# A change to a kernel

A Trainium2 kernel in Tile. Each change is traced through the code before it is run; then its result is given, and at the end why.

## The inputs

From the reference program:

~~~python
D_MODEL = 1024
BATCH = 1
SEQ = 512
DEPTH = 1
N_HEADS = 8
HEAD_DIM = 64
D_ATT = N_HEADS * HEAD_DIM
IDX_HEADS = 8
IDX_DIM = 32
TOPK_MAX = 256
Q_BLOCK = 128
D_RNN = 1024
RNN_BLOCKS = 16
RNN_BW = D_RNN // RNN_BLOCKS
CONV_W = 4
LRU_C = 8.0
D_FF = 2816
EPS = 1e-6
SPLITS = (D_ATT, HEAD_DIM, HEAD_DIM, IDX_HEADS * IDX_DIM, IDX_DIM, IDX_HEADS,
          D_RNN, D_RNN, D_MODEL, D_MODEL)
N_IN = sum(SPLITS)
kernel_name = "hybrid_dsa_rglru_macaron"
_drawn_inputs = setup_inputs
def setup_inputs(seed: int = 0) -> dict:
    key = jax.random.key(seed)
    ks = jax.random.split(key, 24)
    f32 = jnp.float32
    def w(k, shape, fan_in):
        return jax.random.normal(k, shape, f32) * (fan_in ** -0.5)
    def gain(k, shape):
        return 1.0 + 0.01 * jax.random.normal(k, shape, f32)
    u = jax.random.uniform(ks[13], (DEPTH, D_RNN), f32, minval=0.9, maxval=0.999)
    a0 = u ** (1.0 / LRU_C)
    lam = jnp.log(a0) - jnp.log1p(-a0)
    return {
        "x": jax.random.normal(ks[0], (BATCH, SEQ, D_MODEL), f32),
        "ffn1_norm": gain(ks[1], (DEPTH, D_MODEL)),
        "ffn1_wg": w(ks[2], (DEPTH, D_MODEL, D_FF), D_MODEL),
        "ffn1_wu": w(ks[3], (DEPTH, D_MODEL, D_FF), D_MODEL),
        "ffn1_wd": w(ks[4], (DEPTH, D_FF, D_MODEL), D_FF),
        "mix_norm": gain(ks[5], (DEPTH, D_MODEL)),
        "w_in": w(ks[6], (DEPTH, D_MODEL, N_IN), D_MODEL),
        "conv_w": w(ks[7], (DEPTH, CONV_W, D_RNN), CONV_W),
        "conv_b": 0.01 * jax.random.normal(ks[8], (DEPTH, D_RNN), f32),
        "rg_wa": w(ks[9], (DEPTH, RNN_BLOCKS, RNN_BW, RNN_BW), RNN_BW),
        "rg_ba": 0.01 * jax.random.normal(ks[10], (DEPTH, D_RNN), f32),
        "rg_wx": w(ks[11], (DEPTH, RNN_BLOCKS, RNN_BW, RNN_BW), RNN_BW),
        "rg_bx": 0.01 * jax.random.normal(ks[12], (DEPTH, D_RNN), f32),
        "rg_lam": lam,
        "w_att_proj": w(ks[14], (DEPTH, D_ATT, D_MODEL), D_ATT),
        "w_rnn_proj": w(ks[15], (DEPTH, D_RNN, D_MODEL), D_RNN),
        "w_out": w(ks[16], (DEPTH, D_MODEL, D_MODEL), D_MODEL),
        "ffn2_norm": gain(ks[17], (DEPTH, D_MODEL)),
        "ffn2_wg": w(ks[18], (DEPTH, D_MODEL, D_FF), D_MODEL),
        "ffn2_wu": w(ks[19], (DEPTH, D_MODEL, D_FF), D_MODEL),
        "ffn2_wd": w(ks[20], (DEPTH, D_FF, D_MODEL), D_FF),
        "final_norm": gain(ks[21], (D_MODEL,)),
    }
def setup_inputs(seed=0):
    import zlib
    import numpy as np
    out = dict(_drawn_inputs(seed))
    spreads = {}
    factors = {'ffn1_norm': 8.0,
     'mix_norm': 7.183,
     'conv_b': 12.101,
     'rg_ba': 64.0,
     'rg_bx': 64.0,
     'ffn2_norm': 55.463,
     'final_norm': 30.109}
    for name, (base, spread) in spreads.items():
        noise = np.random.default_rng([zlib.crc32(name.encode()), seed]).standard_normal(out[name].shape)
        drawn = base * np.exp(spread * noise) if base else spread * noise
        out[name] = __import__('jax').numpy.asarray(drawn.astype(out[name].dtype))
    for name, factor in factors.items():
        out[name] = (out[name] * factor).astype(out[name].dtype)
    return out
~~~

## The kernel

This version passes the check below. Parts that the changes do not touch are left out, as marked.

~~~python
from contextlib import ExitStack
import numpy as np
import concourse.bass as bass
import concourse.tile as tile
from concourse import mybir
from concourse._compat import with_exitstack
from concourse.masks import make_identity
F32 = mybir.dt.float32
F32R = mybir.dt.float32r
AF = mybir.ActivationFunctionType
ALU = mybir.AluOpType
P = 128
S = 512
D = 1024
KD = D // P
DFF = 2816
KF = DFF // P
NH = 8
HD = 64
TOPK = 128
QB = 128
NQ = S // QB
EPS = 1e-6
NEG = -3.0e38
TAKEN = -3.4e38
SPLIT = -3.2e38
ENGINES = {mybir.EngineType.PE, mybir.EngineType.DVE, mybir.EngineType.Activation, mybir.EngineType.Pool, mybir.EngineType.SP}
CHUNKS = ((0, 7), (7, 14), (14, 22))
EARLY, LATE, SLACK, HEADS = 0.3, 1.0, 1.5, 4
AHEAD = 3
SLACKI = 2.5
GROUP = 2
AS = 3
SLOTS = 60
RAWS = 3
QLAG = 10.0
WARM = 8
HS = S // 2
LEAD = 4
APART = 10
DIRECT = 4
ORDER = """
# ... lines 43 to 47 left out
V_CW, V_CB, V_BA, V_BX, V_LAM = 32, 64, 72, 80, 88
NV = 96
class Plan:
    HOP = {"PE": 0.2, "DVE": 0.12, "ACT": 0.12, "POOL": 0.15, "SP": 0.0, "DMA": 0.0}
    SAME = 0.08
    def __init__(self):
        self.clear()
    def clear(self):
        self.time = dict.fromkeys(("PE", "DVE", "ACT", "POOL", "SP", "DMA"), 0.0)
        self.ready, self.read, self.writer, self.table = {}, {}, {}, None
        self.live = {}
    def rewind(self):
        self.time = dict.fromkeys(self.time, 0.0)
        self.ready, self.read, self.writer = {}, {}, {}
    def seen(self, name, by):
        writer = self.writer.get(name)
        if writer is None:
            return -1.0
        return self.ready[name] + ((0.0 if by == "PE" else self.SAME) if writer == by else self.HOP[writer])
    def engine(self, which, engine):
        return Planned(self, which, engine)
    def add(self, which, cost, outs, ins):
        start = self.time[which]
        for i in ins:
            start = max(start, self.seen(i.name, which))
        for o in outs:
            start = max(start, self.ready.get(o.name, -1.0), self.read.get(o.name, -1.0))
        end = self.time[which] = start + cost
        for i in ins:
            self.read[i.name] = max(end, self.read.get(i.name, 0.0))
        for o in outs:
            self.ready[o.name], self.writer[o.name] = end, which
    def copy(self, out, src):
        size = int(np.prod(out.shape)) * 4
        self.add("SP", 0.65, (), (src,))
        if out.shape[0] == P:
            for n in (self.ready, self.read):
                self.time["SP"] = max(self.time["SP"], n.get(out.name, 0.0))
        self.time["DMA"] = max(self.time["DMA"], self.time["SP"]) + size / 3.4e5
        self.writer[out.name] = "DMA"
        self.ready[out.name] = self.read[src.name] = self.time["DMA"] + (3.0 if out.shape[0] == P else QLAG)
    def take(self, tag, tile):
        self.live.setdefault(tag, {})[tile.name] = False
        return tile
    def drop(self, *tiles):
        for held in self.live.values():
            for t in tiles:
                if t.name in held:
                    held[t.name] = True
    def free(self, tag, bufs):
        held, now = self.live.setdefault(tag, {}), self.time["PE"]
        for n in [n for n, dropped in held.items() if dropped and self.read.get(n, 0.0) + 0.2 < now]:
            del held[n]
        return bufs - len(held)
class Planned:
    TABLES = {"Exp": "exp", "Tanh": "exp", "Silu": "silu", "Sqrt": "sqrt", "Sigmoid": "sigmoid"}
    def __init__(self, plan, which, engine):
        self.plan, self.which, self.engine = plan, which, engine
# ... lines 106 to 130 left out
    def dma_start(self, out, src, **kw):
        self.plan.copy(out, src)
        return self.engine.dma_start(out, src, **kw)
    def __getattr__(self, name):
        call = getattr(self.engine, name)
        def emit(*args, **kw):
            given = list(args) + list(kw.values())
            aps = [a for a in given if hasattr(a, "space")]
            outs = aps[:1] + ([kw["accum_out"]] if "accum_out" in kw else [])
            if name == "tensor_tensor_reduce":
                outs.append(args[-1])
            self.plan.add(self.which, self.cost(name, aps, given, "accum_out" in kw), outs, aps[1:])
            return call(*args, **kw)
        return emit
@with_exitstack
def hybrid_kernel(ctx, tc, xt, vec, w1u, w1d, wm, wki, wrg, watt, wrnn, wout, w2u, w2d, both):
# ... lines 147 to 150 left out
    V, A = plan.engine("DVE", nc.vector), plan.engine("ACT", nc.scalar)
    G, T = plan.engine("POOL", nc.gpsimd), plan.engine("PE", nc.tensor)
    Q = plan.engine("SP", nc.sync)
    const = ctx.enter_context(tc.tile_pool(name="const", bufs=1))
    resid = ctx.enter_context(tc.tile_pool(name="resid", bufs=1))
    big = ctx.enter_context(tc.tile_pool(name="big", bufs=SLOTS))
    ptp = ctx.enter_context(tc.tile_pool(name="ptp", bufs=1))
    raw = ctx.enter_context(tc.tile_pool(name="raw", bufs=RAWS))
    wsp = ctx.enter_context(tc.tile_pool(name="wsp", bufs=3))
    tmp = ctx.enter_context(tc.tile_pool(name="tmp", bufs=4))
    patt = ctx.enter_context(tc.tile_pool(name="patt", bufs=3))
    small = ctx.enter_context(tc.tile_pool(name="small", bufs=4))
    psp = ctx.enter_context(tc.tile_pool(name="psp", bufs=4, space=bass.MemoryType.PSUM))
# ... lines 164 to 166 left out
    def nm(s):
        cnt[0] += 1
        return f"{s}_{cnt[0]}"
    def slot(dt=F32, name="s"):
        return plan.take("slot", big.tile([P, S], dt, tag="slot", name=nm(name)))
    def work(name="t", cols=S):
        return plan.take("tmp", tmp.tile([P, cols], F32, tag="tmp", name=nm(name)))
    def awork(name="a"):
        return patt.tile([P, S], F32, tag="att", name=nm(name))
    def psum(tag="mm"):
        return psp.tile([P, S], F32, tag=tag, name=nm(tag))
    def psaux():
        return psum("aux")
    vt = const.tile([P, NV], F32, name="vt")
    x = [resid.tile([P, S], F32, name=f"x{k}") for k in range(KD)]
    ident = const.tile([P, P], F32, name="ident")
    mean = const.tile([P, P], F32, name="mean")
    epst = const.tile([P, 1], F32, name="epst")
    acc = resid.tile([P, S], F32, name="acc")
    rstd = resid.tile([P, S], F32, name="rstd")
    def col(base, k):
        return vt[:, base + k:base + k + 1]
    WMAX = KD * P
    def wtiles(cols):
        r = raw.tile([P, WMAX], F32, tag="raw", name=nm("wr"))[:, :cols]
        h = wsp.tile([P, WMAX], F32R, tag="wh", name=nm("wh"))[:, :cols]
        l = wsp.tile([P, WMAX], F32R, tag="wl", name=nm("wl"))[:, :cols]
        return r, h, l
    def wsplit(r, h, l):
        A.activation(h, r, AF.Copy)
        V.tensor_sub(l, r, f(h))
    def wload(src, cols):
        r, h, l = wtiles(cols)
        Q.dma_start(r, src)
        wsplit(r, h, l)
        return h, l
    def mm3(ps, w, c, y, start, stop):
        h, l = w
        yh, yl = y
        T.matmul(ps, h[:, c], yh, start=start, stop=False)
        T.matmul(ps, h[:, c], yl, start=False, stop=False)
        T.matmul(ps, l[:, c], yh, start=False, stop=stop)
    def gemm(ps, w, ys, ks, first=True, last=True, m=P, since=0, upto=None):
        n = len(ks)
        for i, k in list(enumerate(ks))[since:upto]:
            mm3(ps, w, slice(i * m, (i + 1) * m), ys[k], first and i == 0, last and i == n - 1)
    def split(src, h, l):
        A.activation(h, src, AF.Copy)
        V.tensor_sub(l, src, f(h))
    def square(k, sq, E):
        if E is A:
            A.activation(sq, x[k], AF.Square)
        else:
            E.tensor_mul(sq, x[k], x[k])
    def norm_sum(k):
        if k == 0:
            square(k, acc, A)
        else:
            sq = work("sq")
            square(k, sq, A)
            V.tensor_add(acc, acc, sq)
            plan.drop(sq)
    def norm_tile(k, g, sums=True):
        if sums:
            norm_sum(k)
        yh, yl = slot(F32R, "yh"), slot(F32R, "yl")
        A.activation(yh, x[k], AF.Copy, scale=col(g, k))
        V.scalar_tensor_tensor(yl, x[k], col(g, k), f(yh), op0=ALU.mult, op1=ALU.subtract)
        return yh, yl
    def waits(which, *tiles, aux=0, att=0, slots=0, key=None, mm=0, tmps=0):
        return which, tiles, aux, att, slots, key, mm, tmps
    def norm_steps(*sums, blocks=range(NQ)):
        pc, n = psaux(), len(blocks)
        for i, a in enumerate(sums):
            if i:
                yield waits("PE", a)
            for j, b in enumerate(blocks):
                T.matmul(pc[:, j * QB:(j + 1) * QB], a[:, b * QB:(b + 1) * QB], mean, start=i + j == 0,
                         stop=i == len(sums) - 1 and j == n - 1)
        yield waits("ACT", pc)
        sd = small.tile([P, NQ], F32, tag="st", name=nm("sd"))[:, :n]
        A.activation(sd, pc.rearrange("p (b c) -> p b c", c=QB)[:, :n, 0], AF.Sqrt, bias=epst)
        yield waits("DVE", sd)
        rs = small.tile([P, NQ], F32, tag="m8", name=nm("rs"))[:, :n]
        V.reciprocal(rs, sd)
        yield waits("PE", rs)
        pb = psaux()[:, :n * QB]
        for j in range(n):
            T.transpose(pb[:, j * QB:(j + 1) * QB], rs[:, j:j + 1].to_broadcast([P, P]), ident)
        yield waits("ACT", pb)
        A.activation(rstd[:, blocks[0] * QB:(blocks[-1] + 1) * QB], pb, AF.Copy)
    def norm_rest(steps):
        for _ in steps:
            pass
    lo, hi = slice(0, HS), slice(HS, S)
    def moving_operands(g):
        moving.update((n, []) for n in ("n11", "b21", "t2", "t1", "r", "q", "n22"))
        held = []
        for k in ("pth", "ptl"):
            t = ptp.tile([P, NQ * S], F32R, tag=k, name=nm("cm"))
            held.extend(t[:, i * S:(i + 1) * S] for i in range(NQ))
        def rounded(name, src, sign=1.0):
            o = held.pop(0) if len(held) else slot(F32R, "cm")
            moving[name].append(o)
            A.activation(o[:, lo], src, AF.Copy, scale=sign)
            return o, src
        def moved(name, src, soon=False):
            o, _ = rounded(name, src)
            if soon:
                V.tensor_sub(o[:, hi], src, f(o[:, lo]))
                return
            A.activation(o[:, hi], src, AF.Copy, scale=-1.0)
            G.dma_start(o[:, hi], src, accum_op=ALU.add)
        def negated(o, src):
            V.scalar_tensor_tensor(o[:, hi], src, -1.0, f(o[:, lo]), op0=ALU.mult, op1=ALU.subtract)
# ... lines 282 to 304 left out
    def ffn_act(pg, pu):
        tg, tu = work("tg"), slot(F32, "h")
        V.tensor_mul(tg, pg, rstd)
        A.activation(tg, tg, AF.Silu)
        V.tensor_mul(tu, pu, rstd)
        V.tensor_mul(tu, tu, tg)
        return tu
    def ffn_up(y, wu, n0, hs, g, waiting=(), given=()):
        H = KD // 2 * P
        f0 = n0 + DIRECT
        count = KF - f0
        ws = []
        direct = [(n, j) for n in range(n0, f0) for j in range(2)]
        raws, split_, sums, gates = list(given), [], [], []
        def fetch():
            if len(raws) < len(direct):
                r = raw.tile([P, WMAX], F32, tag="raw", name=nm("wr"))
                Q.dma_start(r, wu[direct[len(raws)]])
                raws.append(r)
        def prepare_direct():
            r = raws[len(split_)]
            h, l = (wsp.tile([P, WMAX], F32R, tag=t, name=nm(t)) for t in ("wh", "wl"))
            split_.append((h, l))
            A.activation(h, r, AF.Copy)
            yield
            V.tensor_sub(l, r, f(h))
        def results_direct(d):
            n, j = direct[d]
            if j == 0:
                gates.append(work("tg"))
                V.tensor_mul(gates[-1], sums[d], rstd)
                A.activation(gates[-1], gates[-1], AF.Silu)
                yield
            else:
# ... lines 339 to 341 left out
                V.tensor_mul(h, h, gates.pop())
                hs.append(h)
        def together(*steps):
            steps = list(steps)
            while steps:
                for i in list(steps):
                    try:
                        next(i)
                    except StopIteration:
                        steps.remove(i)
        class W:
            pass
        def load(w):
# ... lines 355 to 357 left out
            o.x = raw.tile([P, WMAX], F32, tag="raw", name=nm("wr"))
# ... lines 359 to 363 left out
            Q.dma_start(o.a22, v[:, H:])
            ws.append(o)
            yield
            G.dma_start(o.s1, v[:, H:], accum_op=ALU.add)
# ... lines 368 to 375 left out
        def prepare(i):
            p, w = stream[i]
            o = ws[w]
            if i % 2 == 0:
                units.append([wsp.tile([P, WMAX], F32R, tag=t, name=nm(t)) for t in ("wh", "wl")])
# ... lines 381 to 389 left out
        def products(i):
            p, w = stream[i]
            o = ws[w]
            if p == 1:
                o.beta = psum("mm")
            elif p == 2:
                o.p2 = psum("aux")
            elif p == 5:
                o.gamma = psum("aux")
            acc_ = {2: lambda: o.p2, 5: lambda: o.gamma, 3: lambda: o.gamma}.get(p, lambda: o.beta)()[:, lo]
            h, l = (t[:, i % 2 * H:(i % 2 + 1) * H] for t in units[i // 2])
            starts, opens = p in (1, 2, 5), dict(skip_group_check=p not in (1, 2, 5))
            for j in range(KD // 2):
                c = slice(j * P, (j + 1) * P)
                m = moving[{1: "n11", 2: "b21", 6: "t2", 5: "t1", 7: "r", 4: "q", 3: "n22"}[p]][j]
                T.matmul(acc_, h[:, c], m[:, lo], start=starts and j == 0, stop=False, **opens)
                T.matmul(acc_, h[:, c], m[:, hi], start=False, stop=False, **opens)
                T.matmul(acc_, l[:, c], m[:, lo], start=False, stop=j == KD // 2 - 1, **opens)
        def results(i):
            p, w = stream[i]
            o = ws[w]
            if p == 1:
                o.t1, o.t2 = (work("tg"), work("tg")) if o.j == 0 else (awork("tu"), awork("tu"))
                A.activation(o.t1[:, lo], o.beta[:, lo], AF.Copy)
            elif p == 2:
# ... lines 415 to 417 left out
            elif p == 7:
                A.activation(o.t2[:, hi], o.beta[:, lo], AF.Copy)
                V.tensor_add(o.t2[:, hi], o.gamma[:, lo], o.t2[:, hi])
                if o.j:
                    o.h2 = slot(F32, "h")
                    V.tensor_mul(o.h2[:, hi], o.t2[:, hi], ws[w - 1].t2[:, hi])
                else:
                    A.activation(o.t2[:, hi], o.t2[:, hi], AF.Silu)
            elif p == 4:
                if o.j:
                    V.tensor_mul(o.h2[:, lo], o.beta[:, lo], ws[w - 1].t2[:, lo])
                else:
                    A.activation(o.t2[:, lo], o.beta[:, lo], AF.Silu)
            elif p == 3:
                V.scalar_tensor_tensor(o.t1[:, hi], o.gamma[:, lo], -1.0, o.t1[:, hi], op0=ALU.mult, op1=ALU.subtract)
                if o.j:
                    o.h1 = slot(F32, "h")
                    V.tensor_mul(o.h1, o.t1, ws[w - 1].t1)
                    hs.extend((o.h1, o.h2))
                else:
                    A.activation(o.t1, o.t1, AF.Silu)
        with tc.manual_schedule(engines=ENGINES):
# ... lines 440 to 443 left out
            for d, (n, j) in enumerate(direct):
                sums.append(psum(("aux", "mm")[n % 2]))
                if d == 1:
                    norm_rest(norm)
                    hs.extend(ffn_act(*p) for p in waiting)
                gemm(sums[d], split_[d], y, range(KD), last=False, upto=KD // 2)
                steps = [results_direct(d - 1)] if d else []
                if d + 2 < len(direct):
# ... lines 452 to 460 left out
                if d in (4, 6):
                    load_ = load(len(ws))
                if d >= 4:
                    next(load_, None)
# ... lines 465 to 471 left out
            for i in range(len(stream)):
# ... lines 473 to 479 left out
                else:
                    halve(hs, f0 + i + LEAD - len(stream))
                if i % 14 == 12 and i // 14 < f0:
                    halve(hs, i // 14)
                if i % 7 == 1 and len(ws) < count:
                    load_ = load(len(ws))
                next(load_, None)
            results(len(stream) - 1)
    def halve(hs, n):
        if type(hs[n]) is not tuple:
            hh, hl = slot(F32R, "hh"), slot(F32R, "hl")
            split(hs[n], hh, hl)
            hs[n] = hh, hl
    def ffn_down(hs, wd, done, tiles=KD):
        for n in range(tiles):
            po = psum(("mm", "aux")[n % 2])
            if n == 0:
                ws = [wload(wd[n, :, a * P:b * P], (b - a) * P) for a, b in CHUNKS[:2]]
                for k in range(CHUNKS[0][1]):
                    halve(hs, k)
                for i, (a, b) in enumerate(CHUNKS):
                    gemm(po, ws[i], hs, range(a, b), first=a == 0, last=b == KF)
                    if i == 0:
                        a, b = CHUNKS[2]
                        for k in range(CHUNKS[1][0], CHUNKS[1][1]):
                            halve(hs, k)
                        ws.append(wload(wd[n, :, a * P:b * P], (b - a) * P))
                        for k in range(a, b):
                            halve(hs, k)
            else:
                for a, b in CHUNKS:
                    w = wload(wd[n, :, a * P:b * P], (b - a) * P)
                    gemm(po, w, hs, range(a, b), first=a == 0, last=b == KF)
            V.scalar_tensor_tensor(x[n], po, 0.5, x[n], op0=ALU.mult, op1=ALU.add)
            done(n)
    V.memset(mean, 1.0 / D)
# ... lines 516 to 518 left out
    for _ in range(WARM):
        T.matmul(idle_ps[:, :P], mean, mean, start=True, stop=True)
    WS = [wtiles(KD * P) for _ in range(3)]
    WP = [psum() for _ in range(3)]
# ... lines 523 to 525 left out
    warm = small.tile([P, 1], F32, tag="st", name="warm")
    A.activation(warm, epst, AF.Silu)
    CH = 2
    for k in range(KD):
        if k:
            Q.dma_start(x[k], xt[k])
        if k % CH == 0:
            c = slice(k * P, (k + CH) * P)
            for i in range(3):
                Q.dma_start(WS[i][0][:, c], wsrc[i][:, c])
    AH = [ptp.tile([P, NQ * S], F32, tag=k, name=nm("ahead")) for k in ("pth", "ptl")]
    AH = [t[:, i * WMAX:(i + 1) * WMAX] for t in AH for i in range(2)]
    for r, src in zip(AH, (w1u[1, 1], w1u[2, 0], w1u[2, 1], w1u[3, 0])):
        Q.dma_start(r, src)
    def given(r):
        h, l = (wsp.tile([P, WMAX], F32R, tag=t, name=nm(t)) for t in ("wh", "wl"))
        wsplit(r, h, l)
        return h, l
    y = []
    for k in range(KD):
        y.append(norm_tile(k, V_G1, False))
        if k % CH == 0:
            c = slice(k * P, (k + CH) * P)
            for r, h, l in WS:
                wsplit(r[:, c], h[:, c], l[:, c])
        for i in range(3):
            mm3(WP[i], WS[i][1:], slice(k * P, (k + 1) * P), y[k], k == 0, k == KD - 1)
    pu, w = psum(), given(AH[0])
    for k in range(KD):
        norm_sum(k)
    gemm(pu, w, y, range(KD))
    hs = []
    ffn_up(y, w1u, 2, hs, V_G1, ((WP[0], WP[1]), (WP[2], pu)), AH[1:])
    zt = slot(F32, "zt")
    z, e, s_, s2 = (zt[:, 8 * i:8 * i + 8] for i in range(4))
    cc = const.tile([P, 8], F32, name="cc")
# ... lines 562 to 578 left out
    y = []
    ffn_down(hs, w1d, lambda n: y.append(norm_tile(n, V_GM)))
    rgw = {}
    def gate_weights(t):
        yield waits("PE", slots=2)
        r, w = slot(F32, "gr")[:, :2 * P], slot(F32R, "gw")
        h, l = w[:, :2 * P], w[:, 2 * P:]
        Q.dma_start(r, wrg[t])
        yield waits("ACT", r)
        A.activation(h, r, AF.Copy)
        yield waits("DVE", h)
        V.tensor_sub(l, r, f(h))
        plan.drop(r)
        rgw[t] = h, l
# ... lines 593 to 597 left out
    def aux():
        return plan.take("aux", psaux())
    def main():
        return plan.take("mm", psum())
    def att(name):
        return plan.take("att", awork(name))
    def due(item, slack=None):
        if item[0] is None:
            return True
        which, tiles, na, nt, ns, key, nm, nw = item[0]
        now = plan.time["PE"]
# ... lines 609 to 619 left out
    def advance(items, item):
        try:
            item[0] = next(item[1])
            return True
        except StopIteration:
            items.remove(item)
            return False
    found = []
    def masks():
# ... lines 629 to 635 left out
        for n in range(len(steps) + 4):
# ... lines 637 to 665 left out
            if n < len(steps):
# ... lines 667 to 669 left out
                pl = pls[qb, h] = aux()
                T.matmul(pl[:, :nk], QI[h][:, qb * QB:(qb + 1) * QB], KI[:, :nk], start=True, stop=True)
                if n == len(steps) - 1:
                    plan.drop(KI)
                    ready.add("index")
    def top_keys():
        for _ in range(1, NQ):
# ... lines 677 to 681 left out
            for r in range(TOPK // 8):
                m8 = small.tile([P, 8], F32, tag="m8", name=nm("m8"))
# ... lines 684 to 689 left out
    def head(qb, half, j, out, before):
        am = AM[qb]
        nk = (qb + 1) * QB
        nw = max(nk, 2 * QB)
        qs = slice(qb * QB, (qb + 1) * QB)
        h = half * 4 + j
        KH, KL = KV
        vvv = VV[0].rearrange("p (b c) -> p b c", c=P)
        yield waits("PE", QS[h], KL, aux=1)
        sc = aux()
        T.matmul(sc[:, :nw], QS[h][:, qs], KH[:, :nw], start=True, stop=False)
        T.matmul(sc[:, :nw], QS[h][:, qs], KL[:, :nw], start=False, stop=True)
        yield waits("DVE", sc, am, att=1)
        pm = att("pm")
        st = small.tile([P, 4], F32, tag="st", name=nm("st"))
# ... lines 705 to 725 left out
        if not out:
            out["n"] = 0
            for k in ("pth", "ptl"):
                out[k] = ptp.tile([P, NQ * S], F32R, tag=k, name=nm(k)).rearrange("p (b c) -> p b c", c=S)
        pth, ptl = out["pth"], out["ptl"]
        c = slice(j * QB, (j + 1) * QB)
        p3 = pt[:, :nk].rearrange("p (b c) -> p b c", c=QB)
        A.activation(pth[:, :qb + 1, c], p3, AF.Copy)
# ... lines 734 to 739 left out
        yield waits("PE", ptl, aux=1)
        po = aux()
        for b in range(qb + 1):
            T.matmul(po, vvv[:, b, :], pth[:, b, :], start=b == 0, stop=False)
            T.matmul(po, vvv[:, b, :], ptl[:, b, :], start=False, stop=b == qb)
        if qb == NQ - 1 and half:
            plan.drop(VV[0])
        yield waits("ACT", po, att=1)
        ready.add((qb, half))
        lo = att("lo")
        A.activation(lo[0:64, :], po[64:128, :], AF.Copy)
        yield waits("DVE", lo)
        v4 = lambda ap: ap[0:64, :].rearrange("p (r s c) -> p r s c", r=2, s=2)
        for r in range(2):
            for s in range(2):
                V.tensor_add(ATT[half * 2 + r][s * 64:(s + 1) * 64, qs], v4(po)[:, r, s, :], v4(lo)[:, r, s, :])
        plan.drop(po, lo)
    todo = [(qb, half, j) for qb in range(NQ) for half in range(2) for j in range(4)]
    outs = {}
    active = [[None, masks(), 0, SLACKI]]
    def tick():
        for item in list(follow):
            while due(item) and advance(follow, item):
                pass
        moved = True
        while moved:
            moved = False
# ... lines 767 to 775 left out
    def idle():
        plan.time["PE"] += 3 * S / 2.4e3
        idles.append(1)
        assert len(idles) < 500, [(i[0], i[1]) for i in follow + active]
        tick()
    idles = []
    jobs, lasts = [], {}
    def dense(src, n, ys, then, m=P):
        jobs.append((src, n, ys, then, m))
    def run_jobs():
        raws, ws, begun = [], [], []
        def fetch():
            if len(raws) < len(jobs):
                src, n, _, _, m = jobs[len(raws)][:5]
                t = wtiles(KD * P)
                Q.dma_start(t[0][:, :n * m], src)
                raws.append(t)
        def begin():
            if len(begun) < len(jobs):
                n, m = jobs[len(begun)][1], jobs[len(begun)][4]
                r, h, l = raws[len(begun)]
                if m == P:
                    A.activation(h[:, :n * P], r[:, :n * P], AF.Copy)
                else:
                    v = lambda t, w: t[:, :n * w].rearrange("p (k c) -> p k c", c=w)
                    rv, hv = v(r, m), v(h, P)
                    A.activation(hv[:, :, 0:m], rv, AF.Copy)
                    A.activation(hv[:, :, m:64], rv[:, :, 0:64 - m], AF.Copy)
                begun.append((r, h, l))
        def prepare():
            if len(ws) < len(begun):
                n, m = jobs[len(ws)][1], jobs[len(ws)][4]
                r, h, l = begun[len(ws)]
                if m == P:
                    V.tensor_sub(l[:, :n * P], r[:, :n * P], f(h[:, :n * P]))
                else:
                    v = lambda t, w: t[:, :n * w].rearrange("p (k c) -> p k c", c=w)
                    rv, hv = v(r, m), v(h, P)
                    V.tensor_sub(hv[:, :, 64:64 + m], rv, f(hv[:, :, 0:m]))
                ws.append((h, l))
        for n in range(RAWS):
            fetch()
# ... lines 818 to 823 left out
        for i, (src, n, ys, then, m, *starts) in enumerate(jobs):
# ... lines 825 to 828 left out
            for k in range(n):
                if m == P:
                    mm3(ps, ws[i], slice(k * P, (k + 1) * P), ys[k], k == 0, k == n - 1)
                else:
                    if k:
                        T.matmul(ps[:m, :], ws[i][0][:, k * P:k * P + m], ys[k][1], start=False, stop=False)
                    T.matmul(ps[:64 + m, :], ws[i][0][:, k * P:k * P + 64 + m], ys[k][0], start=k == 0, stop=k == n - 1)
                    if not k:
                        T.matmul(ps[:m, :], ws[i][0][:, k * P:k * P + m], ys[k][1], start=False, stop=False)
                if k == 1:
                    begin()
# ... lines 840 to 842 left out
                if k == n - 1:
                    ws[i] = None
                    for pair in lasts.get(i, ()):
                        plan.drop(*pair)
# ... lines 847 to 850 left out
    wi = const.tile([P, NQ * 8], F32, name="wi")
    KI = slot(F32R, "KI")
    QI = []
    for k in ("pth", "ptl"):
        q = ptp.tile([P, NQ * S], F32R, tag=k, name=nm("QI"))
        QI.extend(q[:, j * S:(j + 1) * S] for j in range(4))
    KV, VV, QS = [], [], []
    gates, ATT, rnn, hrec, RN, SGR, SGA, M, MS, y2 = [], [], [], [], [], [], [], [], [], []
    YN = []
    def index_key(ps):
        yield waits("DVE", rstd, key="norm", tmps=2)
        kw, kl = work("kw"), work("kl")
        V.tensor_mul(kl[:40, :], ps[64:104, :], rstd[64:104, :])
        V.tensor_mul(kw[:40, :], ps[:40, :], rstd[:40, :])
# ... lines 865 to 878 left out
    def index_query(t):
        def then(ps):
            yield waits("DVE", rstd, key="norm", tmps=1)
            qf = work("qf")
            V.tensor_mul(qf, ps, rstd)
            plan.drop(ps)
# ... lines 885 to 899 left out
    def normalize():
# ... lines 901 to 903 left out
        for k in range(KD):
            yield waits("DVE", rstd, tmps=1)
            t = work("yf")
            V.scalar_tensor_tensor(t, x[k], col(V_GM, k), rstd, op0=ALU.mult, op1=ALU.mult)
            yield waits("ACT", t, slots=2)
# ... lines 909 to 914 left out
    def key_value(ps):
        yield waits("DVE", ps, rstd, key="norm", tmps=1)
        kv = work("kv")
        V.tensor_mul(kv, ps, rstd)
        plan.drop(ps)
        yield waits("PE", kv, aux=1, slots=3)
        KH, KL = slot(F32R, "KH"), slot(F32R, "KL")
# ... lines 922 to 924 left out
        for b in range(NQ):
            T.transpose(pv[:, b * 64:(b + 1) * 64], kv[64:128, b * QB:(b + 1) * QB], ident[64:128, 64:128])
        for o in (slice(0, 64), slice(64, 128)):
            A.activation(KH[o, :], kv[0:64, :], AF.Copy)
        yield waits("ACT", pv)
        vvv = VV[0].rearrange("p (b c) -> p b c", c=P)
        pvv = pv[:, :4 * 64].rearrange("p (b c) -> p b c", c=64)
        A.activation(vvv[:, :, 0:64], pvv, AF.Copy)
        for o in (slice(0, 64), slice(64, 128)):
            V.tensor_sub(KL[o, :], kv[0:64, :], f(KH[0:64, :]))
        plan.drop(kv)
# ... lines 936 to 938 left out
    def query(t):
        def then(ps):
            yield waits("ACT", ps, slots=2)
            QS.extend(slot(F32R, "QS") for _ in range(2))
            o = (slice(0, 64), slice(64, 128))
            for j in range(2):
                A.activation(QS[2 * t + j][o[j], :], ps[o[j], :], AF.Copy, scale=-1.0)
# ... lines 946 to 952 left out
                for _ in range(4):
                    ATT.append(slot(F32, "ATT"))
                ready.add("QS")
        return then
    def recurrent(t):
        def then(ps):
            yield waits("ACT", ps, slots=1)
            xc = slot(F32, "xc")
            A.activation(xc, ps, AF.Identity, scale=col(V_CW + 24, t), bias=col(V_CB, t))
            yield waits("DVE", xc)
            for j in range(3):
                V.scalar_tensor_tensor(xc[:, 3 - j:], ps[:, :S - 3 + j], col(V_CW + 8 * j, t), xc[:, 3 - j:],
                                       op0=ALU.mult, op1=ALU.add)
            plan.drop(ps)
            yield waits("ACT", xc, slots=2)
            xh, xl = slot(F32R, "xh"), slot(F32R, "xl")
            A.activation(xh, xc, AF.Copy)
            yield waits("DVE", xh)
            V.tensor_sub(xl, xc, f(xh))
            while t not in rgw:
                yield waits("SP")
            yield waits("PE", xl, rgw[t][1], mm=2)
            w, pgs = rgw.pop(t), []
            for b in range(2):
                pgs.append(main())
                mm3(pgs[b], w, slice(b * P, (b + 1) * P), (xh, xl), True, True)
            plan.drop(w[0], xh, xl)
            yield waits("ACT", *pgs, slots=2)
            r, i = slot(F32, "r"), slot(F32, "i")
            A.activation(i, pgs[1], AF.Tanh, scale=0.5, bias=hb[:, t:t + 1])
            fn = AF.Identity if t % GROUP < GROUP - 1 else AF.Sigmoid
            A.activation(r, pgs[0], fn, bias=col(V_BA, t))
            plan.drop(*pgs)
            yield waits("DVE", i)
            V.scalar_tensor_tensor(i, i, 1.0, xc, op0=ALU.add, op1=ALU.mult)
            plan.drop(xc)
            gates.append((t, r, i))
            if t % GROUP < GROUP - 1:
                return
            group = gates[:]
            gates.clear()
            for _, r, _ in group[:-1]:
                A.activation(r, r, AF.Sigmoid)
            ths = []
            for t_, r, _ in group:
                yield waits("ACT", r, slots=1, tmps=1)
                c = cc[:, t_:t_ + 1]
                th = slot(F32, "th")
                A.activation(th, r, AF.Tanh, scale=c)
                A.activation(r, r, AF.Exp, scale=c)
                a2 = work("a2")
                A.activation(a2, r, AF.Square)
                yield waits("DVE", a2)
                V.scalar_tensor_tensor(th, a2, 1.0, th, op0=ALU.add, op1=ALU.mult)
                plan.drop(a2)
                ths.append(th)
            yield waits("ACT", th)
            for th in ths:
                A.activation(th, th, AF.Sqrt, scale=-1.0)
            for th, (_, r, i) in zip(ths, group):
                yield waits("DVE", i, th)
                V.scalar_tensor_tensor(i, i, 0.5, th, op0=ALU.mult, op1=ALU.mult)
                V.tensor_tensor_scan(th, r, i, 0.0, ALU.mult, ALU.add)
                plan.drop(r, i)
                hrec.append(th)
        return then
    GK, GC = (2 / np.pi) ** 0.5, 0.044715
    def gelu_gate(t):
        def then(ps):
            yield waits("ACT", ps, slots=1, tmps=1)
            ge, gu = slot(F32, "ge"), work("gu")
            A.activation(gu, ps, AF.Square)
            A.activation(ge, ps, AF.Copy)
            plan.drop(ps)
            yield waits("DVE", ge)
            V.scalar_tensor_tensor(gu, gu, 1 / GC, ge, op0=ALU.add, op1=ALU.mult)
            yield waits("ACT", gu)
            A.activation(gu, gu, AF.Tanh, scale=GK * GC)
            yield waits("DVE", gu)
            V.scalar_tensor_tensor(ge, gu, 1.0, ge, op0=ALU.add, op1=ALU.mult)
            plan.drop(gu)
            while len(hrec) <= t:
                yield waits("SP")
            yield waits("DVE", hrec[t])
            V.scalar_tensor_tensor(ge, ge, 0.5, hrec[t], op0=ALU.mult, op1=ALU.mult)
            plan.drop(hrec[t])
            rnn.append(ge)
            if t < KD - 1:
                return
            for ge in rnn:
                yield waits("ACT", ge, slots=2)
                rh, rl = slot(F32R, "rh"), slot(F32R, "rl")
                A.activation(rh, ge, AF.Copy)
                yield waits("DVE", rh)
                V.tensor_sub(rl, ge, f(rh))
                plan.drop(ge)
                RN.append((rh, rl))
        return then
    def merge_gate(SG, early=False):
        def then(ps):
            yield waits("DVE" if early else "ACT", ps, slots=1, **({"key": "norm"} if early else {}))
            sg = slot(F32, "sg")
            SG.append(sg)
            if early:
                V.tensor_mul(sg, ps, rstd)
                yield waits("ACT", sg)
                A.activation(sg, sg, AF.Tanh, scale=0.5)
            else:
                A.activation(sg, ps, AF.Tanh, scale=0.5)
            plan.drop(ps)
        return then
    def merge_rnn(ps):
        m = SGR.pop(0)
        yield waits("DVE", m)
        V.scalar_tensor_tensor(m, m, 1.0, ps, op0=ALU.add, op1=ALU.mult)
        plan.drop(ps)
        M.append(m)
        if len(M) == KD:
            for r in RN:
                plan.drop(*r)
    def merge_att(ps):
        sg = SGA.pop(0)
        yield waits("DVE", sg)
        V.scalar_tensor_tensor(sg, sg, 1.0, ps, op0=ALU.add, op1=ALU.mult)
        plan.drop(ps)
        m = M.pop(0)
        V.tensor_add(sg, sg, m)
        plan.drop(m)
        yield waits("ACT", sg, slots=2)
        mh, ml = slot(F32R, "mh"), slot(F32R, "ml")
        A.activation(mh, sg, AF.Copy)
        yield waits("DVE", mh)
        V.tensor_sub(ml, sg, f(mh))
        plan.drop(sg)
        MS.append((mh, ml))
    def output(t):
        def then(ps):
            V.scalar_tensor_tensor(x[t], ps, 0.5, x[t], op0=ALU.mult, op1=ALU.add)
            plan.drop(ps)
            yield waits("ACT", x[t], slots=2, tmps=1)
            y2.append(norm_tile(t, V_G2))
        return then
    class Late:
        def __init__(self, got):
            self.got = got
        def __getitem__(self, k):
            while len(self.got()) <= k:
                idle()
            return self.got()[k]
    AT = []
    def split_attention():
        while active or todo:
            yield waits("SP")
        for at in ATT:
            yield waits("ACT", at, slots=2)
            h, l = slot(F32R, "ath"), slot(F32R, "atl")
            A.activation(h, at, AF.Copy)
            yield waits("DVE", h)
            V.tensor_sub(l, at, f(h))
            plan.drop(at)
            AT.append((h, l))
    yn = Late(lambda: YN)
    kinds = {
        "i": lambda t: (wm[5 + t], KD, y, index_query(t)),
        "k": lambda t: (wki, KD, y, index_key, 40),
        "v": lambda t: (wm[4], KD, y, key_value),
        "e": lambda t: (wm[31 + t], KD, y, merge_gate(SGR, True)),
        "q": lambda t: (wm[t], KD, yn, query(t)),
        "x": lambda t: (wm[7 + t], KD, yn, recurrent(t)),
        "g": lambda t: (wm[15 + t], KD, yn, gelu_gate(t)),
        "r": lambda t: (wm[31 + t], KD, yn, merge_gate(SGR)),
        "a": lambda t: (wm[23 + t], KD, yn, merge_gate(SGA)),
        "R": lambda t: (wrnn[t], KD, Late(lambda: RN), merge_rnn),
        "A": lambda t: (watt[t], 4, Late(lambda: AT), merge_att),
        "O": lambda t: (wout[t], KD, Late(lambda: MS), output(t)),
    }
    order = ORDER.split()
    for job in order:
        dense(*kinds[job[0]](int(job[1:])))
    order = dict((job, n) for n, job in enumerate(order))
    jobs[0] += (normalize,)
    jobs[order["R1"]] += (split_attention,)
    for t in range(KD):
        jobs[max(0, order[f"x{t}"] - AHEAD)] += (lambda t=t: gate_weights(t),)
    lasts[max(n for job, n in order.items() if job[0] in "ikve")] = y
    lasts[max(n for job, n in order.items() if job[0] in "qxgra")] = YN
    with tc.manual_schedule(engines=ENGINES):
        run_jobs()
    hs = []
    ffn_up(y2, w2u, 0, hs, V_G2)
    def done(n):
        sq = acc if n == 0 else work("sq")
        square(n, sq, A)
        if n:
            V.tensor_add(acc, acc, sq)
        A.activation(x[n], x[n], AF.Copy, scale=col(V_GF, n))
    ffn_down(hs, w2d, done, KD - 1)
    n, e = KD - 1, x[KD - 1]
    po, ws = psum(), []
    for a, b in CHUNKS:
        ws += [(wload(w2d[n, :, a * P:b * P], (b - a) * P), i) for i in range(b - a)]
    for k in range(APART):
        w, i = ws[k]
        mm3(po, w, slice(i * P, (i + 1) * P), hs[k], k == 0, k == APART - 1)
    V.scalar_tensor_tensor(e, po, 0.5, e, op0=ALU.mult, op1=ALU.add)
    last, scaled = work("last"), work("eg")
    steps = norm_steps(acc, last, blocks=(0, 1))
    next(steps)
    pc = psaux()
    for j in range(2):
        T.matmul(pc[:, j * QB:(j + 1) * QB], acc[:, (2 + j) * QB:(3 + j) * QB], mean, start=j == 0, stop=False)
    pos = [psum()[:, :HS] for _ in range(2)]
    def products(h, a, b):
        for k in range(a, b):
            w, i = ws[k]
            mm3(pos[h], w, slice(i * P, (i + 1) * P), [t[:, (lo, hi)[h]] for t in hs[k]], k == APART, k == KF - 1)
    def squares(c, ps):
        V.scalar_tensor_tensor(e[:, c], ps, 0.5, e[:, c], op0=ALU.mult, op1=ALU.add)
        V.tensor_mul(last[:, c], e[:, c], e[:, c])
    def finish(k):
        if k % 2 or k == 0:
            o.append(slot(F32, "o"))
        oc = o[-1].rearrange("p (k c) -> p k c", k=2)
        dst = oc[:, 1 - k % 2, :]
        if k < KD - 1:
            V.tensor_mul(dst, x[k][:, lo], rstd[:, lo])
        else:
            V.scalar_tensor_tensor(dst, x[k][:, lo], col(V_GF, k), rstd[:, lo], op0=ALU.mult, op1=ALU.mult)
        if k in (0, KD - 1):
            Q.dma_start(out[k], dst)
        elif k % 2 == 0:
            Q.dma_start(out[k - 1:k + 1].rearrange("k p c -> p k c"), oc)
    turned = {}
    def turn(k, j, src):
        if k % 4 == 0:
            turned[j, k // 4] = psum(("mm", "aux")[j == 1 and k == 4])
        T.transpose(turned[j, k // 4][:, k % 4 * QB:(k % 4 + 1) * QB], src[:, (2 + j) * QB:(3 + j) * QB], ident)
    o = []
    with tc.manual_schedule(engines=ENGINES):
        products(0, APART, KF)
    if True:
        squares(lo, pos[0])
        products(1, APART, APART + 3)
        for _ in range(3):
            next(steps)
        products(1, APART + 3, APART + 5)
        norm_rest(steps)
        products(1, APART + 5, KF)
        for k in range(KD - 3):
            finish(k)
        squares(hi, pos[1])
        A.activation(scaled[:, hi], e[:, hi], AF.Copy, scale=col(V_GF, n))
        for k, j in [(k, j) for j in range(2) for k in range(KD - 1)]:
            if (k, j) == (3, 1):
                for i in range(2):
                    T.matmul(pc[:, i * QB:(i + 1) * QB], last[:, (2 + i) * QB:(3 + i) * QB], mean, start=False, stop=i == 1)
            turn(k, j, x[k])
        for j in range(2):
            turn(n, j, scaled)
        sd, rs = (small.tile([P, NQ], F32, tag=t, name=nm("sd"))[:, :2] for t in ("st", "m8"))
        A.activation(sd, pc.rearrange("p (b c) -> p b c", c=QB)[:, :2, 0], AF.Sqrt, bias=epst)
        V.reciprocal(rs, sd)
        ot = [slot(F32, "ot") for _ in range(4)]
        for j in range(2):
            V.tensor_scalar(ot[2 * j], turned[j, 0], rs[:, j:j + 1], None, op0=ALU.mult)
            A.activation(ot[2 * j + 1], turned[j, 1], AF.Copy, scale=rs[:, j:j + 1])
            for i in range(2):
                Q.dma_start(turned_out[j, :, i * S:(i + 1) * S], ot[2 * j + i])
        for k in range(KD - 3, KD):
            finish(k)
def _tiles(w, kt, m=P):
    k, n = w.shape
    return w.reshape(kt, P, n // m, m).transpose(2, 1, 0, 3).reshape(n // m, P, kt * m)
def _cols(v):
    return v.reshape(-1, KD, P).transpose(2, 0, 1).reshape(P, -1)
def _layout(i):
    up = lambda g, u: np.stack([_tiles(g[0], KD), _tiles(u[0], KD)], axis=1)
    down = lambda d: _tiles(d[0], KF)
    w = i["w_in"][0]
    rg = np.zeros((KD, 2, 64, 2, 2, 64), np.float32)
    for n, g in enumerate(("rg_wa", "rg_wx")):
        for b in range(2):
            rg[:, b, :, n, b] = i[g][0].reshape(KD, 2, 64, 64)[:, b]
    rg = rg.reshape(KD, P, 2 * P)
    vec = np.concatenate(
        [_cols(i[n]) for n in ("ffn1_norm", "mix_norm", "ffn2_norm", "final_norm")]
        + [_cols(i["conv_w"][0]), _cols(i["conv_b"][0]), _cols(i["rg_ba"][0]), _cols(i["rg_bx"][0]), _cols(i["rg_lam"][0])], axis=1)
    return {
        "xt": i["x"][0].T.reshape(KD, P, S),
        "vec": vec,
        "w1u": up(i["ffn1_wg"], i["ffn1_wu"]),
        "w1d": down(i["ffn1_wd"]),
        "wm": _tiles(np.concatenate([w[:, :896], w[:, 936:]], axis=1), KD),
        "wki": _tiles(w[:, 896:936], KD, 40)[0],
        "wrg": rg,
        "watt": _tiles(i["w_att_proj"][0], 4),
        "wrnn": _tiles(i["w_rnn_proj"][0], KD),
        "wout": _tiles(i["w_out"][0], KD),
        "w2u": up(i["ffn2_wg"], i["ffn2_wu"]),
        "w2d": down(i["ffn2_wd"]),
    }
def kernel(**inputs):
    import concourse.bacc as bacc
    from concourse.bass_utils import run_bass_kernel_spmd as run
    arrays = {k: np.ascontiguousarray(v) for k, v in _layout({k: np.asarray(v) for k, v in inputs.items()}).items()}
    nc = bacc.Bacc("TRN2", target_bir_lowering=False, num_devices=1)
    args = [nc.dram_tensor(k, v.shape, mybir.dt.from_np(v.dtype), kind="ExternalInput").ap() for k, v in arrays.items()]
    args.append(nc.dram_tensor("out", (2, D * S // 2), F32, kind="ExternalOutput").ap())
    with tile.TileContext(nc) as tc:
        hybrid_kernel(tc, *args)
    r = run(nc, [arrays], core_ids=[0])
    first, second = r.results[0]["out"].reshape(2, D * S // 2)
    return np.concatenate([first.reshape(D, HS).T, second.reshape(HS, D)])[None]
~~~

## The check

Each version is built for the chip and then run in the instruction-level simulator with its race detector on. The run must end, and the outputs must be finite and agree with the reference within bounds. A version can fail by a data race, a semaphore race, a deadlock, NaN or inf, wrong values, a read of memory that it has not written, or a refusal by the build. The simulator fills memory that was never written with NaN and refuses most reads of bytes that still belong to an earlier tile. Tile gives a tile its slot at its first write; tiles of one tag take their slots in the order in which the code first writes them, while other ready work may be reordered; a deadlock over slots is found when the kernel is built.

## Change 1, to the kernel above

~~~diff
--- before.py
+++ after.py
@@ -1155,7 +1155,7 @@
         w, i = ws[k]
         mm3(po, w, slice(i * P, (i + 1) * P), hs[k], k == 0, k == APART - 1)
     V.scalar_tensor_tensor(e, po, 0.5, e, op0=ALU.mult, op1=ALU.add)
-    last, scaled = work("last"), work("eg")
+    last, scaled = slot(F32,"last"), slot(F32,"eg")
     steps = norm_steps(acc, last, blocks=(0, 1))
     next(steps)
     pc = psaux()
@@ -1190,7 +1190,6 @@
     o = []
     with tc.manual_schedule(engines=ENGINES):
         products(0, APART, KF)
-    if True:
         squares(lo, pos[0])
         products(1, APART, APART + 3)
         for _ in range(3):
~~~

### Trace

1. The hunks:
 - Hunk 1: `last` and `scaled` move from `work` (pool `tmp`, tag "tmp", 4 buffers, [P, 512] F32) to `slot(F32,...)` (pool `big`, tag "slot", 60 buffers, [P, 512] F32).
 - Hunk 2: `if True:` goes, so everything from `squares(lo, pos[0])` to the last `finish(k)` joins `products(0, APART, KF)` inside `tc.manual_schedule(engines=ENGINES)`. It touches PSUM tags mm and aux, slots for `o` and `ot`, "st"/"m8" tiles, and the output DMAs. No statement is reordered.

2. Signature and shapes. `def slot(dt=F32, name="s")` takes the two arguments positionally and returns [P, S] F32, the same as `work` with `cols=S`. The column uses `last[:, c]`, `scaled[:, hi]` and `src[:, (2 + j) * QB:(3 + j) * QB]` reach at most column 512. Both stay in SBUF and F32, so the operands for VectorE, ScalarE and TensorE are of the same kind. This closes.

3. Are there enough slots? At the tail `hs` holds 22 pairs from `hh, hl = slot(F32R, "hh"), slot(F32R, "hl")`, which is 44. The raw `h` tiles are last read by `split`, and `y2` (16) by `ffn_up`, all earlier in the code. New: `last` and `scaled`, 46. `finish` appends at k = 0, 1, 3, 5, 7, five tiles: 51. `ot` takes four: 55 of 60. Nothing needs a release that comes later in the block. Both pools already exist with tags used elsewhere, so there is no SBUF growth.

4. Who writes `last` and `scaled` before a read? `squares(lo, ...)` writes `last[:, 0:256]`. `steps` was made with `blocks=(0, 1)`, so the matmuls resumed by the first of three `next(steps)` read columns 0 to 255 only. `squares(hi, pos[1])` writes 256 to 511; the matmuls at `(k, j) == (3, 1)` read `last[:, (2 + i) * QB:(3 + i) * QB]`, exactly those. `scaled[:, hi]` is written by the activation before `turn(n, j, scaled)`, which reads columns 256 to 511. No unwritten half is read.

5. Can the fixed order make a cycle? PE order: products(0), products(1, 10, 13), the `last` matmuls, products(1, 13, 15), the `rs` transposes, products(1, 15, 22), turns, the `pc` close, turns of `scaled`. VectorE: squares lo, the reciprocal of `norm_steps`, finish 0 to 4, squares hi, the `rs` reciprocal, `ot[0]`, `ot[2]`, finish 5 to 7. ScalarE: `sd`, `rstd`, `scaled`, the second `sd`, `ot[1]`, `ot[3]`.
 Each generator stage is emitted after its producer: matmul, Sqrt, reciprocal, transpose, copy to `rstd`, then `finish(0)`. Every wait points backwards in emitted order, so data dependences form no cycle.

6. PSUM slots, tag mm, 4 buffers: `pos[0]` and `pos[1]` are live after `po` was read by the `e` update. `squares(lo)` frees `pos[0]`, and `squares(hi)` frees `pos[1]` before the turns in code. The turns take mm for (0,0), (0,1) and (1,0): three. Even with `pos[1]` still being read that is four. Tag aux: the `pc` of `norm_steps`, the outer `pc`, `pb`, and turned (1,1): four. Earlier `ffn_down` aux tiles were read by their `x[n]` updates. None waits for a later instruction on its own engine.

7. Does the open accumulation in outer `pc` suffer? It opens before the block with `start=j == 0, stop=False` and continues with `start=False, stop=i == 1`. Only transposes into other banks lie between, and the Trainium skill says `first_mm` clears bits only over the bank and quadrants written. `pc` is a live tile with its own bank, so its partial sums survive. `sd` reads it after the closing matmul; that dependence crosses engines and is tracked by Tile.

8. Small tiles and outputs. The inner `sd`/`rs` and outer `sd`/`rs` use two each of "st" and "m8", with 4 buffers. `finish(k)` writes both halves of `oc` at k = 1,2; 3,4; 5,6 before the paired DMA; k = 0 and 7 send one half. SP issues 0, 2, 4, the four `turned_out` copies, then 6 and 7, each after its emitted writer. `turned[j, 1]` gets its fourth quarter from `turn(n, j, scaled)` before being read.

9. First-write order of tag "slot": `last`, `o` for k = 0, 1, 3, then `scaled`, `ot`, later `o`. With five spare slots no wait over reuse arises. The lines left out of `load` allocate for `ffn_up` only, and neither these nor those left out of `results` alter the `hs` count.

10. Weighing. No fault was found. The riskiest access is the mm allocation for the turns under a fixed order, closed by `squares(hi, pos[1])` standing before them and by the count of four. The forecast is that the version passes, with the tail executed in written order.

Verdict before the run: it passes the check (chance of passing: 90 in 100).

### Result

The version deadlocked.

~~~text
DeadlockException: Deadlock detected!
Tile wh_1910_10865 (needed by I-10868, InstActivation from kernel.py::143) is waiting for a slot of tag 'wh' of pool 'wsp' (bufs=3); all of that tag's slots are held by wh_1901_10847, wh_1904_10853, wh_1907_10859.
Tile wr_1918_10882 (needed by I-10885, InstDMACopy from kernel.py::133) is waiting for a slot of tag 'raw' of pool 'raw' (bufs=3); all of that tag's slots are held by wr_1909_10864, wr_1912_10870, wr_1915_10876.
If the tiles on a line above must be live at the same time, raise bufs= for their tag or give some of them another tag.
  line 1260, in kernel: with tile.TileContext(nc) as tc:
~~~

## Trying a fix

`wh_1910_10865` (I-10868, an activation) waits on `wh_1901`, `wh_1904`, `wh_1907`; `wr_1918_10882` (I-10885, a DMA) waits on raw tiles `wr_1909`, `wr_1912`, `wr_1915`, behind that split. The name numbers rise by three over seven loads without a break. That fits the final `ws +=` comprehension, which calls `wload` for every `i`: 22 loads through three buffers. The held set fits `ws[10]` to `ws[12]`. Each is read by `products(0, ...)` and again by `products(1, ...)`, so `ws[13]` needs the second reads. Removing `if True:` fixed those behind all of `products(0, APART, KF)`, which needs `ws[13]`; previously they could run between. A repair must keep weights resident for both passes. One load per chunk does this: three sets, three buffers, manual order kept. `ffn_down` already loads once per chunk.

~~~diff
--- before.py
+++ after.py
@@ -1151,5 +1151,6 @@
     po, ws = psum(), []
     for a, b in CHUNKS:
-        ws += [(wload(w2d[n, :, a * P:b * P], (b - a) * P), i) for i in range(b - a)]
+        w = wload(w2d[n, :, a * P:b * P], (b - a) * P)
+        ws += [(w, i) for i in range(b - a)]
     for k in range(APART):
         w, i = ws[k]
~~~

The three chunk loads fill exactly the three `raw`, `wh` and `wl` buffers, and nothing later in the tail asks for another, so both product passes can finish in fixed order. Values and column slices stay the same. The remaining risk is a second fault in the fixed tail, but `mm` and `aux` need at most four buffers and `slot` 55 of 60. A pass is likely. Chance of passing: 91 in 100.

The patched version passed the check.

The run confirms that one load per chunk removes the deadlock and that it hid no second fault; the patched version was not run on a chip. The patch cures the fault for the check and keeps both hunks of the change. It gives up only the repeated loads; in return the sets of the second and third chunks stay held through both `products` passes, while the first chunk's set is last read before them, in the loop over `range(APART)`. The try's "must keep weights resident" is too strict: loading the shared sets again for the second pass, or interleaving the two passes, would also remove the wait. Neither was run. No run tested either hunk alone, and that the second-pass matmuls ran between the others before is inferred. No other printed place needs the mend.

## Why change 1 failed

The deciding rule is that a tile keeps its slot until its last use, and `wsp` has `bufs=3`. It is read from the code and from the message, whose lines name the tiles that hold all of a tag's slots. That `manual_schedule` holds PE to the written order is read from its use and the two results, as no printed rule describes it. Before the change, `products(1, ...)` stood outside the block, where its matmuls could likely run between those of `products(0, ...)` and free each set.

On a chip. The build stops while the instructions are being ordered, so no program exists and nothing reaches a chip.

The trace in hindsight. Step 5 went wrong. It wrote out the PE order "products(0), products(1, 10, 13)" and concluded "Every wait points backwards in emitted order", testing data dependences only. A slot wait can point forward, to a release by a matmul that the fixed order places later.

Step 7 also misstated what lies between the two halves of the outer `pc`: besides transposes, the `products` matmuls and the `last` matmuls of `norm_steps` run there. They write other PSUM tiles, so its conclusion stands. Step 5 also listed the `pc` close after the turns of `x[k]`; in the code it stands before `turn(3, 1, x[3])`, with four of those turns still to come. That slip does not bear on the deadlock.

Step 1 omitted the `wsp` pool, whose tiles the moved block reads through `ws[k]`, and the `raw` pool, whose tiles are split into them. Steps 3 and 6 counted only "slot" and PSUM, and no step visited the load comprehension. Setting the twelve sets shared by both `products` passes against three buffers shows the deadlock before any run. Step 10 therefore named the wrong riskiest access. The counts of 55 slots, four mm and four aux buffers stand on the printed lines, and the patched version passed with them.

To carry over. When a change pulls work into a fixed-order block, count for every pool tag read or written there, including tiles allocated before the block, how many are live at once when each is held until its last use in that order, and set the count against `bufs`. Expand comprehensions that allocate: a call inside one runs once per element.
